# A change to a kernel

A Trainium2 kernel in Tile for eight cores. Each change is traced through the code before it is run; then its result is given, and at the end why.

## The inputs

From the reference program:

~~~python
D_MODEL = 1024
BATCH = 1
SEQ = 512
DEPTH = 1
GRID_W = 64
CTX_LEN = 256
F_GROUP_W = 128
F_WIDTH = D_MODEL // 2
F_GROUPS = F_WIDTH // F_GROUP_W
D_INNER = (3 * D_MODEL) // 2
SSD_HEAD_DIM = 64
SSD_HEADS = D_INNER // SSD_HEAD_DIM
SSD_GROUPS = 4
D_STATE = 128
CONV_W = 3
CHUNK = 128
CONV_CH = D_INNER + 2 * SSD_GROUPS * D_STATE
N_BRANCH = 2
P_IN = F_WIDTH + D_INNER + CONV_CH + 2 * SSD_HEADS + N_BRANCH * D_MODEL
N_EXPERTS = 16
EC_FACTOR = 2
EXPERT_FF = D_MODEL
N_MOD = 6
RMS_EPS = 1e-6
kernel_name = "hybrid_fnet_ssd_ec_moe_dit_block"
_drawn_inputs = setup_float32
def setup_float32(seed: int = 0) -> dict:
    key = jax.random.key(0)
    ks = jax.random.split(key, 32)
    nrm = lambda k, shape, s: jax.random.normal(k, shape, jnp.float32) * s
    L = DEPTH
    dt0 = jnp.exp(jax.random.uniform(ks[12], (L, 2, SSD_HEADS), jnp.float32, np.log(1e-3), np.log(1e-1)))
    return {
        'x': nrm(ks[0], (BATCH, SEQ, D_MODEL), 1.0),
        'c': nrm(ks[1], (BATCH, D_MODEL), 1.0),
        'ctx': nrm(ks[2], (BATCH, CTX_LEN, D_MODEL), 1.0),
        'c_ctx': nrm(ks[3], (D_MODEL,), 1.0),
        'w_mod': nrm(ks[4], (L, D_MODEL, N_MOD * D_MODEL), 0.5 * D_MODEL ** -0.5),
        'b_mod': nrm(ks[5], (L, N_MOD * D_MODEL), 0.02),
        'norm_mix_pre': 1.0 + nrm(ks[6], (L, D_MODEL), 0.05),
        'norm_mix_post': 1.0 + nrm(ks[7], (L, D_MODEL), 0.05),
        'norm_ffn_pre': 1.0 + nrm(ks[8], (L, D_MODEL), 0.05),
        'norm_ffn_post': 1.0 + nrm(ks[9], (L, D_MODEL), 0.05),
        'w_in': nrm(ks[10], (L, D_MODEL, P_IN), D_MODEL ** -0.5),
        'conv_w': nrm(ks[11], (L, CONV_W, CONV_CH), CONV_W ** -0.5),
        'conv_b': nrm(ks[13], (L, CONV_CH), 0.02),
        'dt_bias': dt0 + jnp.log(-jnp.expm1(-dt0)),
        'a_log': jnp.log(jax.random.uniform(ks[14], (L, 2, SSD_HEADS), jnp.float32, 1.0, 16.0)),
        'd_skip': 1.0 + nrm(ks[15], (L, SSD_HEADS), 0.1),
        'ssd_norm': 1.0 + nrm(ks[16], (L, D_INNER), 0.05),
        'w_fourier': nrm(ks[17], (L, F_WIDTH, D_MODEL), F_WIDTH ** -0.5),
        'w_ssd_out': nrm(ks[18], (L, D_INNER, D_MODEL), D_INNER ** -0.5),
        'b_gate': nrm(ks[19], (L, N_BRANCH, D_MODEL), 0.1),
        'w_out': nrm(ks[20], (L, D_MODEL, D_MODEL), D_MODEL ** -0.5),
        'w_router': nrm(ks[21], (L, D_MODEL, N_EXPERTS), D_MODEL ** -0.5),
        'w_e_gate': nrm(ks[22], (L, N_EXPERTS, D_MODEL, EXPERT_FF), D_MODEL ** -0.5),
        'w_e_up': nrm(ks[23], (L, N_EXPERTS, D_MODEL, EXPERT_FF), D_MODEL ** -0.5),
        'w_e_down': nrm(ks[24], (L, N_EXPERTS, EXPERT_FF, D_MODEL), EXPERT_FF ** -0.5),
    }
def setup_float32(seed=0):
    import zlib
    import numpy as np
    out = dict(_drawn_inputs(seed))
    spreads = {}
    factors = {'c_ctx': 2.756, 'norm_ffn_post': 3.822}
    for name, (base, spread) in spreads.items():
        noise = np.random.default_rng([zlib.crc32(name.encode()), seed]).standard_normal(out[name].shape)
        drawn = base * np.exp(spread * noise) if base else spread * noise
        out[name] = __import__('jax').numpy.asarray(drawn.astype(out[name].dtype))
    for name, factor in factors.items():
        out[name] = (out[name] * factor).astype(out[name].dtype)
    return out
def setup_inputs():
    return {k: jnp.asarray(v).astype(jnp.bfloat16) for k, v in setup_float32(0).items()}
~~~

## The kernel

This version passes the check below. Parts that the changes do not touch are left out, as marked.

~~~python
import ml_dtypes
import numpy as np
import concourse.bass as bass
from concourse import mybir
F32 = mybir.dt.float32
F16 = mybir.dt.float16
BF = mybir.dt.bfloat16
ALU = mybir.AluOpType
ACTF = mybir.ActivationFunctionType
AX = mybir.AxisListType
ALL8 = (("core_a", "core_b", "hbm"))
GROUPS = [list(range(8))]
EPS = 1e-6
def input_shard_spec():
    return {
        "w_e_gate": (None, ALL8, None, None),
        "w_e_up": (None, ALL8, None, None),
        "w_e_down": (None, ALL8, None, None),
    }
def _consts():
    bf = ml_dtypes.bfloat16
    k = np.arange(128)[:, None]
# ... lines 23 to 30 left out
    io = np.tile(np.arange(64)[None, :], (128, 2))
# ... lines 32 to 40 left out
    fch = np.zeros((8, 128, 128), np.float16)
# ... lines 42 to 53 left out
def kernel(tc, ins, outs):
    E_ = mybir.EngineType
    with tc.manual_schedule(engines={E_.PE, E_.Activation, E_.DVE, E_.SP}):
        _kernel(tc, ins, outs)
def _kernel(tc, ins, outs):
# ... lines 59 to 69 left out
    sy, ac, ve, gp, pe = nc.sync, nc.scalar, nc.vector, nc.gpsimd, nc.tensor
    with (
        tc.tile_pool(name="big", bufs=9) as bigp,
        tc.tile_pool(name="sb", bufs=1) as sb,
        tc.tile_pool(name="ps", bufs=1, space=bass.MemoryType.PSUM) as psp,
    ):
        def big(name, shape, dt=BF):
            return bigp.tile(shape, dt, name=name, tag="big")
        cur = [sb]
        def T(name, shape, dt=F32, tag=None):
            return cur[0].tile(shape, dt, name=name, tag=tag or name)
        def P0(name, shape, dt=F32):
            return sb.tile(shape, dt, name=name, tag=name)
        def Wt(name, shape, dt=F32):
            return cur[0].tile(shape, dt, name=name, tag="w", bufs=7)
        def PS(name, shape, dt=F32, tag="pp", bufs=4):
            return psp.tile(shape, dt, name=name, tag=tag, bufs=bufs)
        def SM(name, shape, dt=F32):
            return psp.tile(shape, dt, name=name, tag="sm", bufs=2)
        def mm(o, l, r, start=True, stop=True, **kw):
            return pe.matmul(o, l, r, start=start, stop=stop, skip_group_check=True, **kw)
        def rpow(dst, src, scale=1.0):
            ac.activation(dst, src, ACTF.Ln, bias=epst[:, 0:1], scale=scale)
            ac.activation(dst, dst, ACTF.Exp, scale=-0.5)
        def exch(stream, moves, **kw):
            kind = kw.get("kind", "repeat")
            with tc.collective(replica_groups=GROUPS, shared_outs=[m[0] for m in moves], sems=len(moves), stream=stream) as cc:
                for sem, (d, s_, pat) in zip(cc.sems, moves):
                    cc.remote_dma_broadcast_einops(d, s_, remote_sem=sem, **{kind: pat})
                for sem, (d, s_, pat) in zip(cc.sems, moves):
                    cc.wait_inc(sem, 16, acquire=[d])
        ac.preload_act_table_set("natural_log_exp_and_others")
        epst = T("epst", [128, 1], F32)
        gp.memset(epst[:], EPS)
        xin = big("xin", [128, 6, 1024])
        t1s = [big("t1a", [128, 4, 768], F32), big("t1b", [128, 4, 768], F32)]
        hT = big("hT", [128, 8, 768], F16)
        win = big("win", [128, 8, 1024])
        wmod = big("wmod", [128, 6144])
        scr = big("scr", [128, 8192], F16)
        scr2 = big("scr2", [128, 8192], F16)
        cv1 = big("cv1", [128, 4096], F32)
        seqt = scr2[:, 0:4096].rearrange("p (a b c) -> p a b c", a=2, b=4)
        dU = scr2[:, 4096:7168].rearrange("p (d h c t) -> p d h c t", d=2, h=3, c=4)
        pvA = T("pvA", [128, 128], BF)
        cvr = T("cvr", [5, 512], BF)
        bgr = T("bgr", [2, 128], BF)
        gp.memset(cvr[:], 0.0)
        idb = T("idb", [128, 256], BF)
        trt = T("trt", [128, 768], F16)
        cht = T("cht", [128, 128 * 3 + 64 + 128 + 32], F16)
# ... lines 121 to 123 left out
        wm1 = wmod[:, 2048:6144].rearrange("p (k n) -> p k n", k=8)
        xr = ins["x"][0].rearrange("(t p) d -> p t d", p=128)
        WM = ins["w_mod"][0].rearrange("(k p) n -> p k n", p=128)
        W = ins["w_in"][0].rearrange("(k p) n -> p k n", p=128)
# ... lines 128 to 167 left out
        fch = T("fch", [128, 128], F16)
# ... lines 169 to 173 left out
        G = T("G", [128, 8, 2, 64], F32)
        YF = T("YF", [128, 8, 2, 64], F16)
        SSQ = T("SSQ", [128, 8, 64], F32)
# ... lines 177 to 184 left out
        IDB, O15 = idb[:, 0:128], idb[:, 128:256]
        U, L, SL, SU, ONE, IDH = [trt[:, 128 * i : 128 * i + 128] for i in range(6)]
        PE0, PE1, BLK = [cht[:, 128 * i : 128 * i + 128] for i in range(3)]
        JQ = cht[:, 384:448]
        IOTA = cht[:, 448:576]
        S2 = cht[0:64, 576:608]
        IDF = f32t[:, 0:128]
        HSUM = f32t[:, 128:256]
        SLOT = f32t[:, 256:257]
        early = tc.tile_pool(name="early", bufs=1)
# ... lines 195 to 201 left out
        cs4 = T("cs4", [128, 8, 4], F16)
# ... lines 203 to 209 left out
        rbt = []
        def sq(t):
            if t == 1:
                ve.tensor_tensor_reduce(scr[:, 1024:2048], xin[:, t, :], xin[:, t, :], 1.0, 0.0, ALU.mult, ALU.add, ss1[:])
                ac.copy(ss[:, 1:2], ss1[:])
                return
            ac.activation(scr[:, 0:1024], xin[:, t, :], ACTF.Square, accum_out=ss[:, t : t + 1])
        def tr(t):
            px = PS("hpx", [128, 8, 128], BF)
            for k in range(8):
                pe.transpose(px[:, k, :], xin[:, t, 128 * k : 128 * k + 128], IDB)
            pxs[t] = px
        def scale(t, between=None):
            rb = SM("rb", [128, 128])
            mm(rb[:], rs[:, t : t + 1].to_broadcast([128, 128]), IDF)
# ... lines 225 to 240 left out
        scale(0, between=2)
        scale(1, between=3)
# ... lines 243 to 255 left out
        scale(2, between=4)
        scale(3, between=5)
# ... lines 258 to 269 left out
        CX, XX = (512, 768), (0, 512)
        cx, xx = slice(512, 768), slice(0, 512)
# ... lines 272 to 279 left out
        for k in range(8):
# ... lines 281 to 283 left out
            else:
                ac.activation(hT[:, k, cx], src[:, cx], ACTF.Identity, bias=mods[:, k, 1:2], scale=gx[:, k, 1:2])
        def proj(blks, rng, tags=None):
            os_ = [PS("prj", [128, 512], tag=t, bufs=4 if t == "pp" else 1) for t in (tags or ["pp"] * len(blks))]
            n = rng[1] - rng[0]
            for k in range(8):
                for o, blk in zip(os_, blks):
                    mm(o[:, 0:n], win[:, k, 128 * blk : 128 * blk + 128], hT[:, k, rng[0] : rng[1]], start=(k == 0), stop=(k == 7))
            return os_
        def conv(o, j, np_, nrow, rl, a_):
            n = nrow * rl
            P = slice(0, np_)
            w = lambda k: pvb[P, 6 * j + k : 6 * j + k + 1]
            ac.activation(a_, o[P, 0:n], ACTF.Identity, bias=w(3), scale=w(1))
            av_ = a_.rearrange("p (r l) -> p r l", r=nrow)
            ov = o[P, 0:n].rearrange("p (r l) -> p r l", r=nrow)
            ve.scalar_tensor_tensor(av_[:, :, 1:rl], ov[:, :, 0 : rl - 1], w(0), av_[:, :, 1:rl], ALU.mult, ALU.add)
            ve.scalar_tensor_tensor(av_[:, :, 0 : rl - 1], ov[:, :, 1:rl], w(2), av_[:, :, 0 : rl - 1], ALU.mult, ALU.add)
        cv2 = big("cv2", [128, 4096], F32)
        aB, a0, a1 = cv1[:, 0:768], cv1[:, 768:1536], cv1[0:64, 1536:2304]
        aC, sz12 = cv1[:, 2304:2816], cv1[:, 2816:3328]
        sz0 = cv1[64:128, 3328:3840]
        z0p = cv2[64:128, 2048:2560]
        gT = cv2[:, 0:1024].rearrange("p (a q) -> p a q", a=2)
        szw12, szw0 = cv2[:, 1024:1536], cv2[64:128, 1536:2048]
        bT = T("bT", [128, 768], F16)
        cTt = T("cTt", [128, 512], F16)
        xs0 = T("xs0", [128, 768], F16)
        xs1 = T("xs1", [64, 768], F16)
        uT = T("uT", [128, 512], F16)
        wdo = T("wdo", [128, 8, 2, 3], BF)
        ve.tensor_copy(wdo[:], wdt[:, :, :, bass.ds(pid_v * 3, 3)])
        oB, o0 = proj((4, 0), XX)
        pvb = P0("pvb", [128, 24], F32)
        p2_ = SM("pvps2", [128, 24], BF)
        for i in range(4):
            pe.transpose(p2_[:, 6 * i : 6 * i + 5], cvr[:, 128 * i : 128 * i + 128], IDB[0:5, 0:5])
        for i in range(4):
            ve.tensor_copy(pvb[:, 6 * i : 6 * i + 5], p2_[:, 6 * i : 6 * i + 5])
        bgp = SM("bgp", [128, 2], BF)
        pe.transpose(bgp[:], bgr[:], IDB[0:2, 0:2])
        bgc = P0("bgc", [128, 2], F32)
        dI = T("dI", [128, 3, 128], F16)
        dp = SM("dtps", [128, 6, 6])
        for t in range(6):
            for k in range(8):
                mm(dp[:, t, :], hT[:, k, 128 * t : 128 * t + 128], wdo[:, k, :, :].rearrange("p a b -> p (a b)"), start=(k == 0), stop=(k == 7))
        dtr = T("dtr", [128, 6, 6], F32)
        ve.tensor_tensor(dtr[:], dp[:], dbo[:].rearrange("p a b -> p (a b)").unsqueeze(1).to_broadcast([128, 6, 6]), ALU.add)
        o1, oC = proj((1, 5), XX)
        av = T("av", [128, 6], F32)
        dte = T("dte", [128, 6, 6], F32)
        dt = T("dt", [128, 6, 6], F32)
        dtA = T("dtA", [128, 6, 6], F32)
        dth = T("dth", [128, 6, 6], F16)
        conv(oB, 2, 128, 8, 64, aB[:, xx])
        ac.activation(av[:], alo[:].rearrange("p a b -> p (a b)"), ACTF.Exp)
        ac.activation(dte[:], dtr[:], ACTF.Abs)
        ac.activation(dte[:], dte[:], ACTF.Exp, scale=-1.0)
        ac.activation(dte[:], dte[:], ACTF.Ln, bias=1.0)
        ve.scalar_tensor_tensor(dt[:], dtr[:], 0.0, dte[:], ALU.max, ALU.add)
# ... lines 345 to 358 left out
        eA = scr[:, 0:3072].rearrange("p (d h t) -> p d h t", d=2, h=3)
        E = scr[:, 3072:4608].rearrange("p (h t) -> p h t", h=3)
        Mm = scr[:, 4608:6144].rearrange("p (h t) -> p h t", h=3)
        WW = scr[:, 6144:7680].rearrange("p (h t) -> p h t", h=3)
        W2 = T("W2", [128, 3, 512], F16)
        for d, (tri, dst) in enumerate(((U, WW), (L, W2[:]))):
            gp.tensor_tensor(
                dst.rearrange("p h (c t) -> p h c t", c=4),
                tri.unsqueeze(1).unsqueeze(1).to_broadcast([128, 3, 4, 128]),
                dtfc[:, d].unsqueeze(3).to_broadcast([128, 3, 4, 128]),
                ALU.mult,
            )
        gp.tensor_tensor(WW, WW, W2[:], ALU.add)
        oBc, o0c = proj((4, 0), CX, ["yA", "yB"])
        conv(o1, 1, 64, 8, 64, a1[:, xx])
        ac.copy(z0p, o1[64:128, :])
        conv(oBc, 2, 128, 1, 256, aB[:, cx])
        cum = SM("cum", [128, 2, 6, 3])
        for q, (mat, d) in enumerate([(SL, 0), (SU, 1)]):
            v = slice(3 * d, 3 * d + 3)
            mm(cum[:, q], mat, dth[:, :, v], start=True, stop=False)
            tt, ts = (4, 5) if d == 0 else (5, 4)
            mm(cum[:, q, tt], ONE, dth[:, ts, v], start=False, stop=True)
        wst = T("wst", [128, 2, 6, 3], F32)
        ac.activation(wst[:], cum[:], ACTF.Exp)
        ac.preload_act_table_set("silu_and_others")
        (o1c,) = proj((1,), CX)
        conv(o0c, 0, 128, 1, 256, a0[:, cx])
        conv(o1c, 1, 64, 1, 256, a1[:, cx])
        conv(oC, 3, 128, 8, 64, aC)
        ve.tensor_scalar(bgc[:], bgp[:], 0.5, None, ALU.mult)
        ve.tensor_tensor(wst[:], wst[:], dt[:].rearrange("p t (d h) -> p d t h", d=2), ALU.mult)
        ac.activation(bT[:], aB, ACTF.Silu)
        ac.activation(xs0[:], a0, ACTF.Silu)
        ac.activation(xs1[:], a1, ACTF.Silu)
        ac.activation(cTt[:], aC, ACTF.Silu)
        (o2,) = proj((2,), XX)
        (o3,) = proj((3,), XX)
        ac.activation(sz12, o2[:], ACTF.Silu)
        ac.activation(sz0, z0p, ACTF.Silu)
        ac.copy(uT[:], o3[:])
        ac.preload_act_table_set("exp_and_others")
        for h in range(3):
            ve.tensor_scalar(dI[:, h, :], IDH, dso[:, h : h + 1], None, ALU.mult)
        bx = T("bx", [128, 6, 320], F16)
        btok, xtok = bx[:, :, 0:128], bx[:, :, 128:320]
        def tok(t):
            ts = slice(128 * t, 128 * t + 128)
            pt = PS("tps", [128, 320], F16)
            pe.transpose(pt[:, 0:128], bT[:, ts], IDH)
            pe.transpose(pt[:, 128:256], xs0[:, ts], IDH)
            pe.transpose(pt[:, 256:320], xs1[:, ts], IDH[0:64, 0:64])
            ve.tensor_copy(bx[:, t, :], pt[:])
        xw = T("xw", [128, 6, 2, 192], F16)
        def weigh(t0, t1, d, eng):
            eng.tensor_tensor(
                xw[:, t0:t1, d, :].rearrange("p t (h c) -> p t h c", h=3),
                xtok[:, t0:t1, :].rearrange("p t (h c) -> p t h c", h=3),
                wst[:, d, t0:t1, :].unsqueeze(3).to_broadcast([128, t1 - t0, 3, 64]),
                ALU.mult,
            )
        fl = "p c t -> p (c t)"
        def table(d, h):
            ab = SM("abc", [128, 512])
            if d < 2:
                mm(ab[:], ONE, dU[:, d, h].rearrange(fl))
                ac.activation(eA[:, d, h, :], ab[:], ACTF.Exp)
            else:
                mm(ab[:], SL, dU[:, 0, h].rearrange(fl), start=True, stop=False)
                mm(ab[:], SU, dU[:, 1, h].rearrange(fl), start=False, stop=True)
                ac.activation(E[:, h, :], ab[:], ACTF.Exp)
        tok(4)
        tok(5)
        weigh(4, 6, 0, ve)
        weigh(4, 6, 1, gp)
        table(2, 0)
        tok(0)
        tok(1)
        table(2, 1)
        tok(2)
        tok(3)
        weigh(0, 4, 0, ve)
        weigh(0, 2, 1, gp)
        weigh(2, 4, 1, ve)
        table(2, 2)
        cbp = PS("cbp", [128, 512], tag="yA", bufs=1)
        for c in range(4):
            cs_ = slice(128 * c, 128 * c + 128)
            mm(cbp[:, cs_], bT[:, cs_], cTt[:, cs_])
        cbs = scr[:, 7680:8192]
        ac.copy(cbs, cbp[:])
        table(0, 0)
        h0 = SM("h0", [128, 384])
        for i, t in enumerate((4, 5)):
            mm(h0[:], btok[:, t, :], xw[:, t].rearrange("p d c -> p (d c)"), start=(i == 0), stop=(i == 1))
        H = T("H", [128, 2, 4, 192], F16)
        ac.copy(H[:, 0, 0, :], h0[:, 0:192])
        ac.copy(H[:, 1, 3, :], h0[:, 192:384])
        for h in (1, 2):
            table(0, h)
        for h in range(3):
            table(1, h)
        sps_ = {}
        for c in (0, 3, 1, 2):
            sp_ = PS("stt", [128, 384])
            mm(sp_[:], btok[:, c, :], xw[:, c].rearrange("p d c -> p (d c)"))
            sps_[c] = sp_
        ve.tensor_tensor(E, E, WW, ALU.mult)
        ve.tensor_tensor(Mm, E, cbs.unsqueeze(1).to_broadcast([128, 3, 512]), ALU.mult)
        dec = T("dec", [128, 2, 3, 4], F32)
        ve.tensor_copy(dec[:, 0], eA[:, 0].rearrange("p h (c t) -> p h c t", c=4)[:, :, :, 127])
        ve.tensor_copy(dec[:, 1], eA[:, 1].rearrange("p h (c t) -> p h c t", c=4)[:, :, :, 0])
        pq = T("pq", [128, 4, 128], F16)
        pqp = SM("pqp", [128, 4, 128])
        for t in range(4):
            mm(pqp[:, t, :], uT[:, 128 * t : 128 * t + 128], fch[:])
        ac.copy(pq[:], pqp[:])
        for i in range(3):
            c = 3 - i
            for h in range(3):
                hs = slice(64 * h, 64 * h + 64)
                ve.scalar_tensor_tensor(H[:, 0, i + 1, hs], H[:, 0, i, hs], dec[:, 0, h, i : i + 1], sps_[i][:, hs], ALU.mult, ALU.add)
            for h in range(3):
                hs = slice(64 * h, 64 * h + 64)
                ve.scalar_tensor_tensor(H[:, 1, c - 1, hs], H[:, 1, c, hs], dec[:, 1, h, c : c + 1], sps_[c][:, 192 + 64 * h : 256 + 64 * h], ALU.mult, ALU.add)
        for d in range(2):
            ve.tensor_tensor(eA[:, d], eA[:, d], cTt[:].unsqueeze(1).to_broadcast([128, 3, 512]), ALU.mult)
        ve.tensor_scalar(szw12, sz12, pvb[:, 4:5], None, ALU.mult)
        ve.tensor_scalar(szw0, sz0, pvb[64:128, 10:11], None, ALU.mult)
        yA = PS("yA", [128, 512], tag="yA", bufs=1)
        yB = PS("yB", [128, 512], tag="yB", bufs=1)
        yf = T("yf", [128, 2, 512], F16)
        def yo(c, h):
            cs_ = slice(128 * c, 128 * c + 128)
            return (yB[64:128, cs_], yA[0:64, cs_], yA[64:128, cs_])[h]
        for h in range(3):
            hs = slice(64 * h, 64 * h + 64)
# ... lines 496 to 503 left out
        for h in (1, 2, 0):
            hs = slice(64 * h, 64 * h + 64)
            for c in (1, 2, 0, 3):
                cs_ = slice(128 * c, 128 * c + 128)
                mm(yo(c, h), H[:, 0, c, hs], eA[:, 0, h, cs_], start=False, stop=False)
                mm(yo(c, h), H[:, 1, c, hs], eA[:, 1, h, cs_], start=False, stop=True)
        ac.copy(yf[0:64, 1, :], fp)
        ve.tensor_tensor(yf[:, 0, :], yA[:], szw12, ALU.mult)
        ve.tensor_tensor(yf[64:128, 1, :], yB[64:128, :], szw0, ALU.mult)
        exch("x1", [(YF[:], yf[:], "R p a (S q) -> S p R a q")], kind="rearrange")
        o67 = proj((6, 7), XX)
        mp2 = SM("modps2", [128, 4, 4])
        for b in range(4):
            for k in range(8):
                mm(mp2[:, b, :], wm1[:, k, 128 * b : 128 * b + 128], cs4[:, k, :], start=(k == 0), stop=(k == 7))
        y2 = T("y2", [128, 2, 512], BF)
        ml2 = T("ml2", [128, 4], F32)
        ml2b = T("ml2b", [128, 4], F32)
        ve.tensor_tensor(y2[:, 0, :], yA[:], sz12, ALU.mult)
        ve.tensor_tensor(y2[64:128, 1, :], yB[64:128, :], sz0, ALU.mult)
        ac.activation(y2[:, 0, :], y2[:, 0, :], ACTF.Square)
        ac.activation(y2[64:128, 1, :], y2[64:128, 1, :], ACTF.Square)
        for j, o in enumerate(o67):
            ac.activation(gT[:, j, :], o[:], ACTF.Tanh, bias=bgc[:, j : j + 1], scale=0.5)
            ve.tensor_scalar(gT[:, j, :], gT[:, j, :], 0.5, 0.5, ALU.mult, ALU.add)
        exch("xg", [(G[:], gT, "R p a (S q) -> S p R a q")], kind="rearrange")
        ve.tensor_copy(ml2b[:], mp2[:, :, 2])
        ve.tensor_tensor(ml2[:], mp2[:, :, 0], ml2b[:], ALU.add)
        mall2 = P0("mall2", [128, 8, 4], F32)
        exch("x0b", [(mall2[:], ml2[:], "R p f -> S p R f")])
        ac.preload_act_table_set("natural_log_exp_and_others")
        sqp = PS("sqp", [128, 512])
        mm(sqp[:], O15, y2[:, 0, :], start=True, stop=False)
        mm(sqp[:], O15[64:128, :], y2[64:128, 1, :], start=False, stop=True)
        ssq = T("ssq", [128, 512], F32)
        ac.copy(ssq[:], sqp[:])
        exch("x1b", [(SSQ[:], ssq[:], "R p (S q) -> S p R q")], kind="rearrange")
        gc = P0("gc", [128, 4, 8], F32)
        ve.tensor_tensor(mods[:, 16:48, 0], mall2[:].rearrange("p r b -> p (r b)"), pv[:, 16:48], ALU.add)
        ve.tensor_tensor(gc[:, 0], mods[:, 16:24, 0], pv[:, 56:64], ALU.mult)
        ve.tensor_scalar(gc[:, 1], mods[:, 32:40, 0], 1.0, None, ALU.add)
        ve.tensor_tensor(gc[:, 1], gc[:, 1], pv[:, 64:72], ALU.mult)
        ve.tensor_copy(gc[:, 2], mods[:, 24:32, 0])
        ve.tensor_tensor(gc[:, 3], mods[:, 40:48, 0], pv[:, 72:80], ALU.mult)
        gch = P0("gch", [128, 2, 32], F16)
        gcf = gc[:].rearrange("p g k -> p (g k)")
        ve.tensor_copy(gch[:, 0, :], gcf)
        ve.tensor_tensor(gch[:, 1, :], gcf, gch[:, 0, :], ALU.subtract)
        gtp = SM("gtp", [64, 128], F16)
        pe.transpose(gtp[:], gch[:].rearrange("p a b -> p (a b)"), IDH)
        gtr = P0("gtr", [64, 128], F16)
        ve.tensor_copy(gtr[:], gtp[:])
        early.__exit__(None, None, None)
        late = tc.tile_pool(name="late", bufs=1, reuse_waits="tile")
        cur[0] = late.__enter__()
        GB = T("GB", [128, 4, 512], F32)
        for g in range(4):
            gbp = PS("gbp", [128, 4, 128])
            for k in range(8):
                j = k // 4
                i = 8 * g + k
                mm(gbp[64 * j : 64 * j + 64, k % 4, :], S2[:, i : i + 1].to_broadcast([64, 64]), gtr[:])
            ac.copy(GB[:, g, :], gbp[:].rearrange("p a b -> p (a b)"))
        ws = [big("ws0", [128, 8, 1024]), big("ws1", [128, 8, 1024])]
        wo_ = big("wo", [128, 8, 1024])
# ... lines 569 to 573 left out
        sy.dma_start(ws[1][64:128], so[0:64])
        def wload(w_, src, gate=None, halves=(0, 1)):
            for h in halves:
                if gate is not None:
                    ve.tensor_copy(w_[0:1, 4 * h, 0:1], gate)
                sy.dma_start(w_[:, 4 * h : 4 * h + 4, :], src[:, 4 * h : 4 * h + 4, :])
            return w_
        def we(nm, e, gate=None, halves=(0, 1), w_=None):
            w_ = big("%s%d" % (nm, e), [128, 8, 1024]) if w_ is None else w_
            return wload(w_, ins["w_e_" + nm][0, e].rearrange("(k p) n -> p k n", p=128), gate, halves)
        gate1 = YF[0:1, 0, 0, 0:1]
        wload(wo_, ins["w_out"][0].rearrange("(k p) n -> p k n", p=128), gate1)
        wg0 = we("gate", 0, gate1)
        wu0 = we("up", 0, gate1)
        wg1 = we("gate", 1, gate1, (0,))
        rss = T("rss", [128, 64], F32)
        ve.tensor_reduce(rss[:], SSQ[:].rearrange("p r q -> p q r"), axis=AX.X, op=ALU.add)
        rpow(rss[:], rss[:])
        sps = PS("sps", [128, 8, 64], tag="yA", bufs=1)
        fps = PS("fps", [128, 8, 64], tag="yB", bufs=1)
        for n in range(8):
            ns = slice(128 * n, 128 * n + 128)
            for r in range(8):
                mm(fps[:, n, :], ws[1][0:64, r, ns], YF[0:64, r, 1, :], start=(n == 0 and r == 0), stop=(r == 7))
# ... lines 598 to 620 left out
        def rownorm(src, nm):
            sqj = cur[0].tile([128, 512], BF, name="sqj" + nm, tag="sqj", bufs=2)
            s_ = T("ssr" + nm, [128, 1], F32)
            ac.activation(sqj[:], src, ACTF.Square, accum_out=s_[:])
            p = SM("nps", [128, 1])
            mm(p[:], HSUM, s_[:])
            r_ = T("rsr" + nm, [128, 1], F32)
            rpow(r_[:], p[:])
            return r_
# ... lines 630 to 660 left out
        esum = T("esum", [128, 1], F32)
        ac.activation(ex[:], lg[:], ACTF.Exp, bias=nmx[:, 0:1], accum_out=esum[:])
        ve.reciprocal(esum[:], esum[:])
        ve.tensor_scalar(ex[:], ex[:], esum[:, 0:1], None, ALU.mult)
        afp = SM("afp", [16, 64])
        pe.transpose(afp[:], ex[0:64, :], IDF[0:64, 0:64])
        afl = T("afl", [16, 64], F32)
        ve.tensor_copy(afl[:], afp[:])
        HF = big("HF", [128, 8192], F16)
        H2 = HF[:, 0:4096].rearrange("p (r f) -> p r f", r=8)
        AF = T("AF", [16, 8, 64], F32)
        AD = T("AD", [128, 8, 16], F32)
        exch("x2a", [(AF[:], afl[:], "R p f -> S p R f"), (AD[:], ex[:], "R p f -> S p R f")])
        exch("x2", [(H2, h2h[:], "R p f -> S p R f")])
        abp = PS("abp", [128, 512])
        mm(abp[:], selt[:], AF[:].rearrange("p a b -> p (a b)"))
        abs_ = Wt("abs_", [128, 512], F32)
        ac.copy(abs_[:], abp[:])
        atk = T("atk", [128, 8], F32)
        ve.tensor_copy(atk[0:64, :], AD[0:64, :, bass.ds(pid_v * 2, 1)].rearrange("p r a -> p (r a)"))
        ve.tensor_copy(atk[64:128, :], AD[64:128, :, bass.ds(pid_v * 2 + 1, 1)].rearrange("p r a -> p (r a)"))
        gate2 = AF[0:1, 0, 0:1]
        we("gate", 1, gate2, (1,), wg1)
        wd0 = we("down", 0, gate2, (0,))
        ntk = T("ntk", [128, 4], F32)
        ve.tensor_scalar(ntk[:], atk[:, 4:8], -1.0, None, ALU.mult)
        rk = T("rk", [128, 4], F32)
        rk2 = T("rk2", [128, 4], F32)
        jk = Wt("jk", [128, 512], BF)
        jk2 = Wt("jk2", [128, 512], BF)
        for r in range(4):
            ve.tensor_scalar(jk[:], abs_[:], atk[:, r : r + 1], 0.0, ALU.is_gt, ALU.add, accum_out=rk[:, r : r + 1])
        for r in range(4):
            ac.activation(jk2[:], abs_[:], ACTF.Sign, bias=ntk[:, r : r + 1], accum_out=rk2[:, r : r + 1])
        ac.preload_act_table_set("silu_and_others")
        rkh = T("rkh", [128, 8], F16)
        ve.tensor_copy(rkh[:, 0:4], rk[:])
        ve.tensor_scalar(rkh[:, 4:8], rk2[:], 0.5, 255.5, ALU.mult, ALU.add)
        RK = T("RK", [128, 8, 8], F16)
        exch("x3", [(RK[:], rkh[:], "R p f -> S p R f")])
        rdp = SM("rdp", [128, 2, 8])
        mm(rdp[:, 0, :], PE0, rkh[:])
        mm(rdp[:, 1, :], PE1, rkh[:])
        rds = T("rds", [128, 8, 2], F16)
        ve.tensor_copy(rds[:], rdp[:].rearrange("p e r -> p r e"))
        D = T("D", [128, 8, 2, 64], F16)
        iov = IOTA.rearrange("p (e s) -> p e s", e=2).unsqueeze(1)
        for r0, r1_ in ((0, 4), (4, 8)):
            ve.tensor_tensor(
                D[:, r0:r1_],
                iov.to_broadcast([128, r1_ - r0, 2, 64]),
                rds[:, r0:r1_].unsqueeze(3).to_broadcast([128, r1_ - r0, 2, 64]),
                ALU.is_equal,
            )
        gate3 = RK[0:1, 0, 0:1]
        we("down", 0, gate3, (1,), wd0)
        wu1 = we("up", 1, gate3)
        wd1 = we("down", 1, gate3)
        wg, wu, wd = [wg0, wg1], [wu0, wu1], [wd0, wd1]
        xe = [PS("xe0", [128, 4, 128]), PS("xe1", [128, 4, 128])]
        for r in range(8):
            for k in range(4):
                for j in range(2):
                    js = slice(64 * j, 64 * j + 64)
                    mm(xe[j][:, k, :], H2[js, r, 128 * k : 128 * k + 128], D[js, r].rearrange("p e s -> p (e s)"), start=(k == 0 and r == 0), stop=(r == 7))
        xT = T("xT", [128, 8, 128], F16)
# ... lines 727 to 737 left out
        asl = T("asl", [128, 1], F32)
# ... lines 739 to 746 left out
        ye = T("ye", [128, 1024], BF)
        YE = big("YE", [128, 8, 1024])
        def up_proj(w_, e):
            p = PS("pgu", [128, 8, 64])
            for f in range(8):
                for k in range(8):
                    mm(p[:, f, :], w_[e][:, k, 128 * f : 128 * f + 128], xT[:, k, 64 * e : 64 * e + 64], start=(k == 0), stop=(k == 7))
            return p
        def hidden(pg, pu, e):
            sg = Wt("sg%d" % e, [128, 8, 64], F32)
            ac.activation(sg[:], pg[:], ACTF.Silu)
            hd = T("hd%d" % e, [128, 8, 64], BF)
            ve.tensor_tensor(hd[:], sg[:], pu[:], ALU.mult)
            return hd
        def down(hd, e):
            es = slice(64 * e, 64 * e + 64)
            for n in range(2):
                cn = slice(512 * n, 512 * n + 512)
                yp = PS("yep", [128, 512])
                for k in range(8):
                    mm(yp[es, :], hd[:, k, :], wd[e][:, k, cn], start=(k == 0), stop=(k == 7))
                if n == 0:
                    ac.activation(ye[es, cn], yp[es, :], ACTF.Copy, scale=asl[es, 0:1])
                else:
                    ve.tensor_scalar(ye[es, cn], yp[es, :], asl[es, 0:1], None, ALU.mult)
                if e == 1:
                    exch("x4%d%d" % (e, n), [(YE[es, :, cn], ye[es, cn], "R p f -> S p R f")])
            if e == 0:
                exch("x4%d" % e, [(YE[es], ye[es, :], "R p f -> S p R f")])
        pg0 = up_proj(wg, 0)
        pu0 = up_proj(wu, 0)
        hd0 = hidden(pg0, pu0, 0)
        pg1 = up_proj(wg, 1)
        down(hd0, 0)
        pu1 = up_proj(wu, 1)
        hd1 = hidden(pg1, pu1, 1)
        ac.preload_act_table_set("natural_log_exp_and_others")
        ohp = PS("ohp", [128, 8, 64], tag="yA", bufs=1)
        for r in range(8):
            mm(ohp[:, r, :], lr[:, r, :], JQ)
        oh = T("oh", [128, 8, 64], BF)
        ve.tensor_scalar(oh[:], ohp[:], SLOT, None, ALU.is_equal)
        down(hd1, 1)
        fo = PS("fo", [128, 512], tag="yB", bufs=1)
        for j in range(2):
            for r in range(8):
                mm(fo[64 * j : 64 * j + 64, :], oh[:, r, :], YE[:, r, 512 * j : 512 * j + 512], start=(r == 0), stop=(r == 7))
        fm = Wt("fm", [128, 512], F32)
        r3 = rownorm(fo[:], "3")
        ve.tensor_tensor(fm[:], fo[:], GB[:, 3, :], ALU.mult)
        fin = T("fin", [128, 512], BF)
        ve.scalar_tensor_tensor(fin[:], fm[:], r3[:, 0:1], h1t[:], ALU.mult, ALU.add)
        FO = HF[:, 4096:8192].bitcast(BF).rearrange("p (r f) -> p r f", r=8)
        exch("x5", [(FO, fin[:], "R p f -> S p R f")])
        ov = out[0].rearrange("(r q) (j c) -> j q r c", q=64, j=2)
        sy.dma_start(ov[0], FO[0:64])
# ... lines 803 to 805 left out
~~~

## The check

Each version is built for the chip and then run in the instruction-level simulator with its race detector on. The run must end, and the outputs must be finite and agree with the reference within bounds. A version can fail by a data race, a semaphore race, a deadlock, NaN or inf, wrong values, a read of memory that it has not written, or a refusal by the build. The simulator fills memory that was never written with NaN and refuses most reads of bytes that still belong to an earlier tile. Tile gives a tile its slot at its first write; tiles of one tag take their slots in the order in which the code first writes them, while other ready work may be reordered; a deadlock over slots is found when the kernel is built.

## Change 1, to the kernel above

~~~diff
--- before.py
+++ after.py
@@ -88,6 +88,10 @@
             return psp.tile(shape, dt, name=name, tag="sm", bufs=2)
         def mm(o, l, r, start=True, stop=True, **kw):
             return pe.matmul(o, l, r, start=start, stop=stop, skip_group_check=True, **kw)
+        def warm(n):
+            p = PS("warm", [128, 512], tag="yA", bufs=1)
+            for _ in range(n):
+                mm(p[:], IDH, trt[:, 0:512])
         def rpow(dst, src, scale=1.0):
             ac.activation(dst, src, ACTF.Ln, bias=epst[:, 0:1], scale=scale)
             ac.activation(dst, dst, ACTF.Exp, scale=-0.5)
@@ -103,9 +107,9 @@
         gp.memset(epst[:], EPS)
         xin = big("xin", [128, 6, 1024])
         t1s = [big("t1a", [128, 4, 768], F32), big("t1b", [128, 4, 768], F32)]
+        wmod = big("wmod", [128, 6144])
         hT = big("hT", [128, 8, 768], F16)
         win = big("win", [128, 8, 1024])
-        wmod = big("wmod", [128, 6144])
         scr = big("scr", [128, 8192], F16)
         scr2 = big("scr2", [128, 8192], F16)
         cv1 = big("cv1", [128, 4096], F32)
@@ -320,9 +324,6 @@
             pe.transpose(p2_[:, 6 * i : 6 * i + 5], cvr[:, 128 * i : 128 * i + 128], IDB[0:5, 0:5])
         for i in range(4):
             ve.tensor_copy(pvb[:, 6 * i : 6 * i + 5], p2_[:, 6 * i : 6 * i + 5])
-        bgp = SM("bgp", [128, 2], BF)
-        pe.transpose(bgp[:], bgr[:], IDB[0:2, 0:2])
-        bgc = P0("bgc", [128, 2], F32)
         dI = T("dI", [128, 3, 128], F16)
         dp = SM("dtps", [128, 6, 6])
         for t in range(6):
@@ -330,7 +331,8 @@
                 mm(dp[:, t, :], hT[:, k, 128 * t : 128 * t + 128], wdo[:, k, :, :].rearrange("p a b -> p (a b)"), start=(k == 0), stop=(k == 7))
         dtr = T("dtr", [128, 6, 6], F32)
         ve.tensor_tensor(dtr[:], dp[:], dbo[:].rearrange("p a b -> p (a b)").unsqueeze(1).to_broadcast([128, 6, 6]), ALU.add)
-        o1, oC = proj((1, 5), XX)
+        (o1,) = proj((1,), XX)
+        (oC,) = proj((5,), XX)
         av = T("av", [128, 6], F32)
         dte = T("dte", [128, 6, 6], F32)
         dt = T("dt", [128, 6, 6], F32)
@@ -369,10 +371,15 @@
                 ALU.mult,
             )
         gp.tensor_tensor(WW, WW, W2[:], ALU.add)
-        oBc, o0c = proj((4, 0), CX, ["yA", "yB"])
+        (oBc,) = proj((4,), CX, ["yA"])
+        (o0c,) = proj((0,), CX, ["yB"])
         conv(o1, 1, 64, 8, 64, a1[:, xx])
         ac.copy(z0p, o1[64:128, :])
+        conv(oC, 3, 128, 8, 64, aC)
         conv(oBc, 2, 128, 1, 256, aB[:, cx])
+        conv(o0c, 0, 128, 1, 256, a0[:, cx])
+        (o1c,) = proj((1,), CX)
+        conv(o1c, 1, 64, 1, 256, a1[:, cx])
         cum = SM("cum", [128, 2, 6, 3])
         for q, (mat, d) in enumerate([(SL, 0), (SU, 1)]):
             v = slice(3 * d, 3 * d + 3)
@@ -382,11 +389,6 @@
         wst = T("wst", [128, 2, 6, 3], F32)
         ac.activation(wst[:], cum[:], ACTF.Exp)
         ac.preload_act_table_set("silu_and_others")
-        (o1c,) = proj((1,), CX)
-        conv(o0c, 0, 128, 1, 256, a0[:, cx])
-        conv(o1c, 1, 64, 1, 256, a1[:, cx])
-        conv(oC, 3, 128, 8, 64, aC)
-        ve.tensor_scalar(bgc[:], bgp[:], 0.5, None, ALU.mult)
         ve.tensor_tensor(wst[:], wst[:], dt[:].rearrange("p t (d h) -> p d t h", d=2), ALU.mult)
         ac.activation(bT[:], aB, ACTF.Silu)
         ac.activation(xs0[:], a0, ACTF.Silu)
@@ -397,6 +399,13 @@
         ac.activation(sz12, o2[:], ACTF.Silu)
         ac.activation(sz0, z0p, ACTF.Silu)
         ac.copy(uT[:], o3[:])
+        mp2 = SM("modps2", [128, 4, 4])
+        for b in range(4):
+            for k in range(8):
+                mm(mp2[:, b, :], wm1[:, k, 128 * b : 128 * b + 128], cs4[:, k, :], start=(k == 0), stop=(k == 7))
+        bgp = SM("bgp", [128, 2], BF)
+        pe.transpose(bgp[:], bgr[:], IDB[0:2, 0:2])
+        bgc = P0("bgc", [128, 2], F32)
         ac.preload_act_table_set("exp_and_others")
         for h in range(3):
             ve.tensor_scalar(dI[:, h, :], IDH, dso[:, h : h + 1], None, ALU.mult)
@@ -417,6 +426,13 @@
                 wst[:, d, t0:t1, :].unsqueeze(3).to_broadcast([128, t1 - t0, 3, 64]),
                 ALU.mult,
             )
+        ml2 = T("ml2", [128, 4], F32)
+        ml2b = T("ml2b", [128, 4], F32)
+        ve.tensor_copy(ml2b[:], mp2[:, :, 2])
+        ve.tensor_tensor(ml2[:], mp2[:, :, 0], ml2b[:], ALU.add)
+        mall2 = P0("mall2", [128, 8, 4], F32)
+        exch("x0b", [(mall2[:], ml2[:], "R p f -> S p R f")])
+        ve.tensor_scalar(bgc[:], bgp[:], 0.5, None, ALU.mult)
         fl = "p c t -> p (c t)"
         def table(d, h):
             ab = SM("abc", [128, 512])
@@ -431,48 +447,42 @@
         tok(5)
         weigh(4, 6, 0, ve)
         weigh(4, 6, 1, gp)
-        table(2, 0)
-        tok(0)
-        tok(1)
-        table(2, 1)
-        tok(2)
-        tok(3)
+        for t in range(4):
+            tok(t)
         weigh(0, 4, 0, ve)
-        weigh(0, 2, 1, gp)
-        weigh(2, 4, 1, ve)
-        table(2, 2)
+        weigh(0, 4, 1, gp)
+        for h in range(3):
+            table(0, h)
+        h0 = PS("h0", [128, 384], tag="yB", bufs=1)
+        for i, t in enumerate((4, 5)):
+            mm(h0[:], btok[:, t, :], xw[:, t].rearrange("p d c -> p (d c)"), start=(i == 0), stop=(i == 1))
+        H = T("H", [128, 2, 4, 192], F16)
+        ac.copy(H[:, 0, 0, :], h0[:, 0:192])
+        ac.copy(H[:, 1, 3, :], h0[:, 192:384])
+        for h in range(3):
+            table(1, h)
+        sps_ = {}
+        sbk = {}
+        for c in (0, 3, 1, 2):
+            sp_ = PS("stt", [128, 384])
+            mm(sp_[:], btok[:, c, :], xw[:, c].rearrange("p d c -> p (d c)"))
+            sps_[c] = sp_
+        for c in (3, 2, 1):
+            sbk[c] = T("sbk%d" % c, [128, 192], F32)
+            ac.copy(sbk[c][:], sps_[c][:, 192:384])
         cbp = PS("cbp", [128, 512], tag="yA", bufs=1)
         for c in range(4):
             cs_ = slice(128 * c, 128 * c + 128)
             mm(cbp[:, cs_], bT[:, cs_], cTt[:, cs_])
         cbs = scr[:, 7680:8192]
         ac.copy(cbs, cbp[:])
-        table(0, 0)
-        h0 = SM("h0", [128, 384])
-        for i, t in enumerate((4, 5)):
-            mm(h0[:], btok[:, t, :], xw[:, t].rearrange("p d c -> p (d c)"), start=(i == 0), stop=(i == 1))
-        H = T("H", [128, 2, 4, 192], F16)
-        ac.copy(H[:, 0, 0, :], h0[:, 0:192])
-        ac.copy(H[:, 1, 3, :], h0[:, 192:384])
-        for h in (1, 2):
-            table(0, h)
         for h in range(3):
-            table(1, h)
-        sps_ = {}
-        for c in (0, 3, 1, 2):
-            sp_ = PS("stt", [128, 384])
-            mm(sp_[:], btok[:, c, :], xw[:, c].rearrange("p d c -> p (d c)"))
-            sps_[c] = sp_
-        ve.tensor_tensor(E, E, WW, ALU.mult)
-        ve.tensor_tensor(Mm, E, cbs.unsqueeze(1).to_broadcast([128, 3, 512]), ALU.mult)
+            table(2, h)
         dec = T("dec", [128, 2, 3, 4], F32)
         ve.tensor_copy(dec[:, 0], eA[:, 0].rearrange("p h (c t) -> p h c t", c=4)[:, :, :, 127])
+        ve.tensor_tensor(eA[:, 0], eA[:, 0], cTt[:].unsqueeze(1).to_broadcast([128, 3, 512]), ALU.mult)
         ve.tensor_copy(dec[:, 1], eA[:, 1].rearrange("p h (c t) -> p h c t", c=4)[:, :, :, 0])
-        pq = T("pq", [128, 4, 128], F16)
-        pqp = SM("pqp", [128, 4, 128])
-        for t in range(4):
-            mm(pqp[:, t, :], uT[:, 128 * t : 128 * t + 128], fch[:])
-        ac.copy(pq[:], pqp[:])
+        ve.tensor_tensor(eA[:, 1], eA[:, 1], cTt[:].unsqueeze(1).to_broadcast([128, 3, 512]), ALU.mult)
         for i in range(3):
             c = 3 - i
             for h in range(3):
@@ -480,9 +490,14 @@
                 ve.scalar_tensor_tensor(H[:, 0, i + 1, hs], H[:, 0, i, hs], dec[:, 0, h, i : i + 1], sps_[i][:, hs], ALU.mult, ALU.add)
             for h in range(3):
                 hs = slice(64 * h, 64 * h + 64)
-                ve.scalar_tensor_tensor(H[:, 1, c - 1, hs], H[:, 1, c, hs], dec[:, 1, h, c : c + 1], sps_[c][:, 192 + 64 * h : 256 + 64 * h], ALU.mult, ALU.add)
-        for d in range(2):
-            ve.tensor_tensor(eA[:, d], eA[:, d], cTt[:].unsqueeze(1).to_broadcast([128, 3, 512]), ALU.mult)
+                gp.scalar_tensor_tensor(H[:, 1, c - 1, hs], H[:, 1, c, hs], dec[:, 1, h, c : c + 1], sbk[c][:, hs], ALU.mult, ALU.add)
+        ve.tensor_tensor(E, E, WW, ALU.mult)
+        ve.tensor_tensor(Mm, E, cbs.unsqueeze(1).to_broadcast([128, 3, 512]), ALU.mult)
+        pq = T("pq", [128, 4, 128], F16)
+        pqp = SM("pqp", [128, 4, 128])
+        for t in range(4):
+            mm(pqp[:, t, :], uT[:, 128 * t : 128 * t + 128], fch[:])
+        ac.copy(pq[:], pqp[:])
         ve.tensor_scalar(szw12, sz12, pvb[:, 4:5], None, ALU.mult)
         ve.tensor_scalar(szw0, sz0, pvb[64:128, 10:11], None, ALU.mult)
         yA = PS("yA", [128, 512], tag="yA", bufs=1)
@@ -511,27 +526,12 @@
         ve.tensor_tensor(yf[:, 0, :], yA[:], szw12, ALU.mult)
         ve.tensor_tensor(yf[64:128, 1, :], yB[64:128, :], szw0, ALU.mult)
         exch("x1", [(YF[:], yf[:], "R p a (S q) -> S p R a q")], kind="rearrange")
-        o67 = proj((6, 7), XX)
-        mp2 = SM("modps2", [128, 4, 4])
-        for b in range(4):
-            for k in range(8):
-                mm(mp2[:, b, :], wm1[:, k, 128 * b : 128 * b + 128], cs4[:, k, :], start=(k == 0), stop=(k == 7))
+        o67 = list(proj((6,), XX))
         y2 = T("y2", [128, 2, 512], BF)
-        ml2 = T("ml2", [128, 4], F32)
-        ml2b = T("ml2b", [128, 4], F32)
         ve.tensor_tensor(y2[:, 0, :], yA[:], sz12, ALU.mult)
         ve.tensor_tensor(y2[64:128, 1, :], yB[64:128, :], sz0, ALU.mult)
         ac.activation(y2[:, 0, :], y2[:, 0, :], ACTF.Square)
         ac.activation(y2[64:128, 1, :], y2[64:128, 1, :], ACTF.Square)
-        for j, o in enumerate(o67):
-            ac.activation(gT[:, j, :], o[:], ACTF.Tanh, bias=bgc[:, j : j + 1], scale=0.5)
-            ve.tensor_scalar(gT[:, j, :], gT[:, j, :], 0.5, 0.5, ALU.mult, ALU.add)
-        exch("xg", [(G[:], gT, "R p a (S q) -> S p R a q")], kind="rearrange")
-        ve.tensor_copy(ml2b[:], mp2[:, :, 2])
-        ve.tensor_tensor(ml2[:], mp2[:, :, 0], ml2b[:], ALU.add)
-        mall2 = P0("mall2", [128, 8, 4], F32)
-        exch("x0b", [(mall2[:], ml2[:], "R p f -> S p R f")])
-        ac.preload_act_table_set("natural_log_exp_and_others")
         sqp = PS("sqp", [128, 512])
         mm(sqp[:], O15, y2[:, 0, :], start=True, stop=False)
         mm(sqp[:], O15[64:128, :], y2[64:128, 1, :], start=False, stop=True)
@@ -553,6 +553,12 @@
         pe.transpose(gtp[:], gch[:].rearrange("p a b -> p (a b)"), IDH)
         gtr = P0("gtr", [64, 128], F16)
         ve.tensor_copy(gtr[:], gtp[:])
+        o67 += proj((7,), XX)
+        for j, o in enumerate(o67):
+            ac.activation(gT[:, j, :], o[:], ACTF.Tanh, bias=bgc[:, j : j + 1], scale=0.5)
+            ve.tensor_scalar(gT[:, j, :], gT[:, j, :], 0.5, 0.5, ALU.mult, ALU.add)
+        exch("xg", [(G[:], gT, "R p a (S q) -> S p R a q")], kind="rearrange")
+        ac.preload_act_table_set("natural_log_exp_and_others")
         early.__exit__(None, None, None)
         late = tc.tile_pool(name="late", bufs=1, reuse_waits="tile")
         cur[0] = late.__enter__()
@@ -582,10 +588,10 @@
             w_ = big("%s%d" % (nm, e), [128, 8, 1024]) if w_ is None else w_
             return wload(w_, ins["w_e_" + nm][0, e].rearrange("(k p) n -> p k n", p=128), gate, halves)
         gate1 = YF[0:1, 0, 0, 0:1]
-        wload(wo_, ins["w_out"][0].rearrange("(k p) n -> p k n", p=128), gate1)
+        wload(wo_, ins["w_out"][0].rearrange("(k p) n -> p k n", p=128))
         wg0 = we("gate", 0, gate1)
         wu0 = we("up", 0, gate1)
-        wg1 = we("gate", 1, gate1, (0,))
+        wg1 = we("gate", 1, gate1)
         rss = T("rss", [128, 64], F32)
         ve.tensor_reduce(rss[:], SSQ[:].rearrange("p r q -> p q r"), axis=AX.X, op=ALU.add)
         rpow(rss[:], rss[:])
@@ -666,6 +672,7 @@
         pe.transpose(afp[:], ex[0:64, :], IDF[0:64, 0:64])
         afl = T("afl", [16, 64], F32)
         ve.tensor_copy(afl[:], afp[:])
+        warm(6)
         HF = big("HF", [128, 8192], F16)
         H2 = HF[:, 0:4096].rearrange("p (r f) -> p r f", r=8)
         AF = T("AF", [16, 8, 64], F32)
@@ -674,14 +681,14 @@
         exch("x2", [(H2, h2h[:], "R p f -> S p R f")])
         abp = PS("abp", [128, 512])
         mm(abp[:], selt[:], AF[:].rearrange("p a b -> p (a b)"))
+        warm(18)
         abs_ = Wt("abs_", [128, 512], F32)
         ac.copy(abs_[:], abp[:])
         atk = T("atk", [128, 8], F32)
         ve.tensor_copy(atk[0:64, :], AD[0:64, :, bass.ds(pid_v * 2, 1)].rearrange("p r a -> p (r a)"))
         ve.tensor_copy(atk[64:128, :], AD[64:128, :, bass.ds(pid_v * 2 + 1, 1)].rearrange("p r a -> p (r a)"))
         gate2 = AF[0:1, 0, 0:1]
-        we("gate", 1, gate2, (1,), wg1)
-        wd0 = we("down", 0, gate2, (0,))
+        wd0 = we("down", 0, gate2)
         ntk = T("ntk", [128, 4], F32)
         ve.tensor_scalar(ntk[:], atk[:, 4:8], -1.0, None, ALU.mult)
         rk = T("rk", [128, 4], F32)
@@ -701,6 +708,7 @@
         rdp = SM("rdp", [128, 2, 8])
         mm(rdp[:, 0, :], PE0, rkh[:])
         mm(rdp[:, 1, :], PE1, rkh[:])
+        warm(5)
         rds = T("rds", [128, 8, 2], F16)
         ve.tensor_copy(rds[:], rdp[:].rearrange("p e r -> p r e"))
         D = T("D", [128, 8, 2, 64], F16)
@@ -713,7 +721,6 @@
                 ALU.is_equal,
             )
         gate3 = RK[0:1, 0, 0:1]
-        we("down", 0, gate3, (1,), wd0)
         wu1 = we("up", 1, gate3)
         wd1 = we("down", 1, gate3)
         wg, wu, wd = [wg0, wg1], [wu0, wu1], [wd0, wd1]
@@ -760,15 +767,15 @@
             return hd
         def down(hd, e):
             es = slice(64 * e, 64 * e + 64)
-            for n in range(2):
-                cn = slice(512 * n, 512 * n + 512)
+            for n, (c0, c1) in enumerate(((0, 512), (512, 1024)) if e == 0 else ((0, 512), (512, 768), (768, 1024))):
+                cn = slice(c0, c1)
                 yp = PS("yep", [128, 512])
                 for k in range(8):
-                    mm(yp[es, :], hd[:, k, :], wd[e][:, k, cn], start=(k == 0), stop=(k == 7))
+                    mm(yp[es, 0 : c1 - c0], hd[:, k, :], wd[e][:, k, cn], start=(k == 0), stop=(k == 7))
                 if n == 0:
-                    ac.activation(ye[es, cn], yp[es, :], ACTF.Copy, scale=asl[es, 0:1])
+                    ac.activation(ye[es, cn], yp[es, 0 : c1 - c0], ACTF.Copy, scale=asl[es, 0:1])
                 else:
-                    ve.tensor_scalar(ye[es, cn], yp[es, :], asl[es, 0:1], None, ALU.mult)
+                    ve.tensor_scalar(ye[es, cn], yp[es, 0 : c1 - c0], asl[es, 0:1], None, ALU.mult)
                 if e == 1:
                     exch("x4%d%d" % (e, n), [(YE[es, :, cn], ye[es, cn], "R p f -> S p R f")])
             if e == 0:
@@ -788,9 +795,9 @@
         ve.tensor_scalar(oh[:], ohp[:], SLOT, None, ALU.is_equal)
         down(hd1, 1)
         fo = PS("fo", [128, 512], tag="yB", bufs=1)
-        for j in range(2):
+        for j, c0, c1 in ((0, 0, 512), (1, 0, 256), (1, 256, 512)):
             for r in range(8):
-                mm(fo[64 * j : 64 * j + 64, :], oh[:, r, :], YE[:, r, 512 * j : 512 * j + 512], start=(r == 0), stop=(r == 7))
+                mm(fo[64 * j : 64 * j + 64, c0:c1], oh[:, r, :], YE[:, r, 512 * j + c0 : 512 * j + c1], start=(r == 0), stop=(r == 7))
         fm = Wt("fm", [128, 512], F32)
         r3 = rownorm(fo[:], "3")
         ve.tensor_tensor(fm[:], fo[:], GB[:, 3, :], ALU.mult)
~~~

### Trace

1. Hunks in the diff's order.
 - `warm(n)` added: a [128,512] F32 tile, tag `yA`, n matmuls of `IDH` on `trt[:, 0:512]`.
 - `big("wmod")` moves before `hT` (tag `big`, 9 slots).
 - `bgp`/`bgc` leave the spot after `pvb`; `proj((1, 5))` is split.
 - `proj((4, 0), CX)` is split; the `oC`, `o0c`, `o1c` convs move before `cum`; `bgc` is written later.
 - `mp2` and `bgp` (tag `sm`) now sit after `uT`; `ml2`, `mall2`, exchange `x0b` and `bgc` sit before the tables.
 - Order of `tok`, `weigh`, `table` changes; `h0` goes from `sm` to `yB`; `sbk1..3` are new; `cbp` and `table(2,*)` come later; the backward scan goes to `gp`.
 - `proj 6` and `proj 7` are parted; tanh, `xg` and the log-table preload come after `gtr`.
 - `wo_` loses its gate; `wg1` and `wd0` are loaded whole at their first gate.
 - `warm(6)`, `warm(18)`, `warm(5)` are called.
 - `down` for e=1 has three pieces and a stream `x412`; `fo` has three groups.

2. Does `warm` read written bytes? `trt` is taken by `T` while `cur = [sb]`, so it outlives `early`. U, L, SL, SU and IDH all lie in it, and tables and transposes read them earlier. The name is bound before the first call. F16 operands, F32 output of 512 columns: one bank. Each matmul starts and stops, and nobody reads the result. The bank's earlier holder is `sps`; its consumers fall in lines partly left out. Every consumer of PSUM printed after `warm(6)` reads another tile. The next printed `yA` holder is `ohp`, after `warm(5)`. PE completes matmuls in issue order, so successive warm tiles follow each other without a cycle.

3. Slots of `big`. First nine: xin, t1a, t1b, wmod, hT, win, scr, scr2, cv1. All nine have a slot whichever order is written. Then come cv2, ws0, ws1, wo, wg0, wu0, wg1, HF, wd0, wu1, wd1, YE. Could ungated `wload(wo_, ...)` land on live data? If it takes wmod's slot, the last printed reader is the `mp2` loop, which now comes well before. If it takes hT's, the last reader is `proj((7,), XX)`, still earlier in the code than the load. The DMA waits on the release in both cases. The gate was only a one-element DVE copy that delays the load. Both halves of `wo_` are still filled by the SP DMAs.

4. Whole loads of `wg1` and `wd0`. `wload` with halves (0, 1) writes k 0..3 and 4..7, so the removed `we(..., (1,), ...)` calls lose no bytes. wg1's probable slot is scr: last readers are the `yo` matmuls on `eA` and `Mm`, ahead of `x1`, whose landing provides `gate1`. The first half waited for wg1's slot before, too.

5. `pp` ring of four: oB 0, o0 1, o1 2, oC 3, o1c 0, o2 1, o3 2, tok4 3, tok5 0, tok0 1, tok1 2, tok2 3, tok3 0, then stt c=0 1, c=3 2, c=1 3, c=2 0. Can `o1c` wait for something behind it? It needs oB, read by `conv(oB, ...)` on ACT and DVE, printed earlier. o2 needs o0; its reader is in left-out lines 345 to 358, or earlier, and a0[:, xx] has to be filled there since no printed line does it. Four stt tiles need the four tok copies, all earlier on DVE. Then o6, sqp, o7, gbp, gbp: the second gbp needs a slot that the `ssq` copy of sqp or the tanh of o6 frees, and both precede `ac.copy(GB...)` on ACT. No cycle.

6. `sm` ring of two: dtps, cum, mp2, bgp, abc. mp2 needs dtps (read by `dtr`); bgp needs cum (read by the `wst` exp). The first abc, `table(0, 0)`, needs mp2 released by `ml2b` and `ml2`; the second needs bgp released by `bgc`. On DVE those three precede the tok copies and depend only on PE work already issued. Nothing in `dI` needs PE. Six further abc tiles alternate with ACT exps in the same order, (0,h), (1,h), (2,h), then pqp. This closes.

7. `yA` and `yB`. oBc and o0c are each read by their conv before `h0` and `cbp`. `h0` in yB is freed by the two `ac.copy(H...)`, which come before the fp and yB writes. On ACT those copies sit after the `table(0,*)` exps and before `table(1,*)`, and PE issues in the same order. The start flags of lines 496 to 503 are not shown; a start there clears the whole bank in its quadrants, so h0's 384 columns in place of o0c's 256 make no new condition.

8. The moved convs write aC, a0, a1 columns; Silu reads them later. `Identity` is in every table set. bgc is now written before the tanh and by nobody else; `bgp` is a 2-row BF transpose with a BF identity, as its output dtype requires.

9. Backward scan on `gp`. Operands: H (F16, SBUF), dec (F32 pointer, SBUF), sbk (F32, SBUF). GpSimd cannot reach PSUM, and the `ac.copy(sbk[c][:], sps_[c][:, 192:384])` lines keep PSUM off it. Trip i=0: c=3, H[:,1,2] from H[:,1,3] and sbk3; i=1: c=2, sbk2; i=2: c=1, sbk1. Columns 192+64h of sps equal 64h of sbk. c=0 is not needed. Each chained gp step reads what the former wrote on the same partitions; the Trainium skill, "GPSIMD Engine Reference", demands a wait only when another core wrote them, and Tile tracks the edge besides. That skill does not state whether this two-operation instruction exists on Pool; the same engine runs tensor_tensor with broadcasts here. That remains a residual risk.

10. ACT reads sps_[3], [2], [1] while DVE reads sps_[0], [1], [2]. Two readers of one bank would collide, according to the Trainium skill's PSUM page. c=1 and c=2 are shared tiles. Tile serialises same-bank accesses of two engines in a tensor, and the ACT copies are traced first, so DVE waits. DVE work ahead of the scan is needed by no sbk copy except through `ml2b`, `ml2`, `bgc` and the tok and weigh steps, which are earlier.

11. `dec` versus the in-place product: `dec[:, 0]` is read, then eA[:,0] multiplied; `dec[:, 1]` is read, then eA[:,1] multiplied. Column 127 and column 0 still hold the exps. E and Mm now follow the scan but precede the yo section; WW, cbs and E are all complete before.

12. Gaps of xw: h0 uses t=4,5, filled by weigh(4,6,0) and (4,6,1); stt uses 0..3, filled by weigh(0,4,0,ve) and weigh(0,4,1,gp). Complete.

13. `x0b` now precedes `x1` on all eight cores alike. Its source needs `cs4` and `wm1` only, both filled earlier in lines partly left out; no core needs x1 to send it. `xg` still sends gT after both scalings and before `early` exits; G's readers come later. Tanh is in exp_and_others, active until the moved log preload. Square and copy are filler functions. rpow follows the preload.

14. `down(hd1, 1)`: pieces 0:512, 512:768, 768:1024, with yp[es, 0:512], 0:256, 0:256. Every ye column is written, sent once, and lands in the same YE columns. Three streams, x410, x411, x412, have distinct names; one semaphore more.

15. `fo`: groups (0, 0:512), (1, 0:256), (1, 256:512). Third group's start clears bits of quadrants 2 and 3 over the bank, but the second group is already finished (r=7), and only bits are cleared, not data. YE columns are 512:768 and 768:1024. fo is completely covered before `rownorm`.

16. Space: sbk adds 3 x 768 = 2304 B per partition to `early`; the total cannot be formed, and growth is small.

17. Weighing. No certain fault was met. Possible faults: the gp operation's legality, early-pool space, a hidden `yA` reader. The riskiest new access is Pool's scan on state that lies in PSUM, closed by `ac.copy(sbk[c][:], sps_[c][:, 192:384])`. The forecast is that the version passes.

Verdict before the run: it passes the check (chance of passing: 84 in 100).

### Result

The version was refused by the build.

~~~text
ValueError: I-709: Engine Pool is invalid for TensorScalarPtr instruction. Must be DVE. A scalar_tensor_tensor runs only on the Vector engine (DVE), and the compiler refuses the program. Use nc.vector.scalar_tensor_tensor
~~~

## Trying a fix

Step 9 left this fault as its residual risk: I-709 names Pool and TensorScalarPtr, which is the added `gp.scalar_tensor_tensor`. A repair that stays on Pool must supply the same product and sum there; two `gp.tensor_tensor` calls do so and keep the scan off DVE. No other printed line has this slip.

~~~diff
--- before.py
+++ after.py
@@ -489,7 +489,12 @@
                 hs = slice(64 * h, 64 * h + 64)
                 ve.scalar_tensor_tensor(H[:, 0, i + 1, hs], H[:, 0, i, hs], dec[:, 0, h, i : i + 1], sps_[i][:, hs], ALU.mult, ALU.add)
-            for h in range(3):
-                hs = slice(64 * h, 64 * h + 64)
-                gp.scalar_tensor_tensor(H[:, 1, c - 1, hs], H[:, 1, c, hs], dec[:, 1, h, c : c + 1], sbk[c][:, hs], ALU.mult, ALU.add)
+            hbk = cv2[:, 2560:2752]
+            gp.tensor_tensor(
+                hbk.rearrange("p (h c) -> p h c", h=3),
+                H[:, 1, c, :].rearrange("p (h c) -> p h c", h=3),
+                dec[:, 1, :, c : c + 1].to_broadcast([128, 3, 64]),
+                ALU.mult,
+            )
+            gp.tensor_tensor(H[:, 1, c - 1, :], hbk, sbk[c][:], ALU.add)
         ve.tensor_tensor(E, E, WW, ALU.mult)
         ve.tensor_tensor(Mm, E, cbs.unsqueeze(1).to_broadcast([128, 3, 512]), ALU.mult)
~~~

Pool already runs `tensor_tensor` with mixed F16 and F32 operands and a broadcast in `weigh`. The product stays F32 in 192 columns of `cv2` that no printed line names, so no pool grows and only the sum is rounded to F16. Tile orders the six dependent steps. New risk is a left-out user of those columns; older risks are the 2304 bytes of `sbk` and a second fault hidden behind the refusal. A pass is the likelier outcome. Chance of passing: 80 in 100.

The patched version passed the check.

The run confirms that the build takes the two `gp.tensor_tensor` calls and that the values agree with the reference; the patched version was not run on a chip. The patch cures the fault and leaves the backward scan on Pool. The try's words "keep the scan off DVE" hold for the backward half alone: the forward half is still issued on `ve`. It gives up the fused instruction for two and a scratch in `cv2`. That no left-out line needs columns 2560 to 2751 was an assumption, and the run shows no harm from it. The other hunks passed together and were not tested alone.

## Why change 1 failed

The deciding rule comes from the build: a `scalar_tensor_tensor` is accepted on the Vector engine alone, wherever its operands lie. Before the change both halves of the scan were issued on `ve`, and `gp` got only `memset` and `tensor_tensor` in the printed lines. Copying the addend to SBUF settled whether Pool can reach it, not whether Pool accepts the instruction.

On a chip. The build refuses this version, so no program exists and nothing reaches a chip.

The trace in hindsight. Step 9 reached the right line and let it go. It took "the same engine runs tensor_tensor with broadcasts here" as comfort and left "a residual risk", although that is another instruction. Step 17 then wrote "No certain fault was met".

The printed code gave a hint, not a proof: before the change every printed `scalar_tensor_tensor` is on `ve`, in `conv`, `dt`, the scan and `fin`. Someone who knew the builder's engine rule could decide the case from that one line.

Step 17 also speaks of "Pool's scan on state that lies in PSUM", which is wrong: H is an SBUF tile, and only the `sps_` addend was in PSUM. Step 6 miscounts as well: the three `table` loops take nine `abc` tiles, so seven, not six, follow the first two; the ring of two still closes. The early-pool space and the hidden `yA` reader, which step 17 also feared, did not stop the patched version, which keeps `sbk` and the `warm` calls.

To carry over. When a change moves an instruction from `ve` to `gp`, check that this very instruction is accepted on Pool, apart from whether its operands are reachable; `scalar_tensor_tensor` is refused there, while a `tensor_tensor` multiply followed by a `tensor_tensor` add builds.
